# A change to a kernel

A Trainium2 kernel in Tile. Each change is traced through the code before it is run; then its result is given, and at the end why.

## The inputs

From the reference program:

~~~python
D_MODEL = 1024
BATCH = 1
SEQ = 512
DEPTH = 2
CHUNK = 64
Q_BLOCK = 128
ROPE_THETA = 10000.0
LN_EPS = 1e-5
RMS_EPS = 1e-6
A_HEADS = 8
A_HEAD_DIM = 64
IDX_HEADS = 4
IDX_DIM = 64
TOPK_MAX = 256
B_HEADS = 8
B_NOPE = 64
B_ROPE = 32
B_V = 64
B_Q_RANK = 384
B_KV_RANK = 256
C_HEADS = 16
C_HEAD_DIM = D_MODEL // C_HEADS
D_FF = 2816
CONV_WIDTH = 3
EVEN_IN_SIZES = (A_HEADS * A_HEAD_DIM, A_HEAD_DIM, A_HEAD_DIM, IDX_HEADS * IDX_DIM, IDX_DIM, IDX_HEADS, B_Q_RANK, B_KV_RANK, B_ROPE)
EVEN_IN_DIM = sum(EVEN_IN_SIZES)
EVEN_OUT_DIM = A_HEADS * A_HEAD_DIM + B_HEADS * B_V
N_EVEN = (DEPTH + 1) // 2
N_ODD = DEPTH // 2
DEEPNORM_ALPHA = (2 * DEPTH) ** 0.25
DEEPNORM_BETA = (8 * DEPTH) ** -0.25
kernel_name = 'hybrid_dsa_mla_stickbreak_convffn_deepnorm'
_drawn_inputs = setup_inputs
def setup_inputs(seed: int = 0) -> dict:
    key = jax.random.key(seed)
    ks = iter(jax.random.split(key, 23))
    D = D_MODEL
    def nrm(shape, scale):
        return jax.random.normal(next(ks), shape, jnp.float32) * scale
    x = nrm((BATCH, SEQ, D), 1.0)
    c = nrm((BATCH, D), 1.0)
    offsets = jax.random.randint(next(ks), (BATCH, 1), 0, 64, dtype=jnp.int32) * CHUNK
    positions = (offsets + jnp.arange(SEQ, dtype=jnp.int32)[None, :]).astype(jnp.int32)
    return {
        'x': x,
        'c': c,
        'positions': positions,
        'mod_w': nrm((DEPTH, D, 6 * D), 0.1 * D ** -0.5),
        'mod_b': nrm((DEPTH, 6 * D), 0.02),
        'ln_mix_g': 1.0 + nrm((DEPTH, D), 0.02),
        'ln_mix_b': nrm((DEPTH, D), 0.02),
        'ln_ffn_g': 1.0 + nrm((DEPTH, D), 0.02),
        'ln_ffn_b': nrm((DEPTH, D), 0.02),
        'ev_w_in': nrm((N_EVEN, D, EVEN_IN_DIM), D ** -0.5),
        'ev_idx_k_g': 1.0 + nrm((N_EVEN, IDX_DIM), 0.02),
        'ev_idx_k_b': nrm((N_EVEN, IDX_DIM), 0.02),
        'ev_q_norm_g': 1.0 + nrm((N_EVEN, B_Q_RANK), 0.02),
        'ev_kv_norm_g': 1.0 + nrm((N_EVEN, B_KV_RANK), 0.02),
        'ev_w_uq': nrm((N_EVEN, B_Q_RANK, B_HEADS * (B_NOPE + B_ROPE)), B_Q_RANK ** -0.5),
        'ev_w_ukv': nrm((N_EVEN, B_KV_RANK, B_HEADS * (B_NOPE + B_V)), B_KV_RANK ** -0.5),
        'ev_w_out': nrm((N_EVEN, EVEN_OUT_DIM, D), DEEPNORM_BETA * EVEN_OUT_DIM ** -0.5),
        'od_w_qkv': nrm((N_ODD, D, 3 * C_HEADS * C_HEAD_DIM), D ** -0.5),
        'od_w_out': nrm((N_ODD, C_HEADS * C_HEAD_DIM, D), DEEPNORM_BETA * (C_HEADS * C_HEAD_DIM) ** -0.5),
        'ffn_w_up': nrm((DEPTH, D, 2 * D_FF), D ** -0.5),
        'ffn_conv_w': nrm((DEPTH, CONV_WIDTH, D_FF), CONV_WIDTH ** -0.5),
        'ffn_conv_b': nrm((DEPTH, D_FF), 0.02),
        'ffn_w_down': nrm((DEPTH, D_FF, D), DEEPNORM_BETA * D_FF ** -0.5),
    }
def setup_inputs(seed=0):
    import zlib
    import numpy as np
    out = dict(_drawn_inputs(seed))
    spreads = {}
    factors = {'mod_b': 2.793,
     'ev_idx_k_g': 8.0,
     'ev_idx_k_b': 8.0,
     'ev_q_norm_g': 8.0,
     'ev_kv_norm_g': 8.0,
     'ffn_conv_b': 8.0}
    for name, (base, spread) in spreads.items():
        noise = np.random.default_rng([zlib.crc32(name.encode()), seed]).standard_normal(out[name].shape)
        drawn = base * np.exp(spread * noise) if base else spread * noise
        out[name] = __import__('jax').numpy.asarray(drawn.astype(out[name].dtype))
    for name, factor in factors.items():
        out[name] = (out[name] * factor).astype(out[name].dtype)
    return out
~~~

## The kernel

This version passes the check below. Parts that the changes do not touch are left out, as marked.

~~~python
import heapq
import math
from contextlib import ExitStack
import numpy as np
import concourse.bass as bass
import concourse.tile as tile
from concourse import mybir
from concourse._compat import with_exitstack
from concourse.masks import make_identity
F32 = mybir.dt.float32
F32R = mybir.dt.float32r
BF16 = mybir.dt.bfloat16
I32 = mybir.dt.int32
AF = mybir.ActivationFunctionType
ALU = mybir.AluOpType
PSUM = bass.MemoryType.PSUM
P = 128
D = 1024
S = 512
NT = S // P
KD = D // P
FF = 2816
NF = FF // P
AH, IH, BH, CH = 8, 4, 8, 16
ROUNDS = min(256, S // 4) // 8
ALPHA = 4.0 ** 0.25
LN_EPS = 1e-5
RMS_EPS = 1e-6
BIG = 1.0e30
NEG = -1.0e38
MARK = -3.0e38
B_SCALE = 96.0 ** -0.5
TWO_PI_PARTS = []
# ... lines 34 to 39 left out
MAGIC = 1.5 * 2.0 ** 23
PI_IN = 3.1415925
ENGINES = ("tensor", "vector", "scalar", "gpsimd", "sync")
WRITES = ("out", "accum_out")
DMA_RATE = 360.0
DMA_START = 1200.0
DMA_DONE = 980.0
DMA_AHEAD = 3000.0
PE_WINDOW = 4096.0 / 1.2
HOP = {
# ... lines 50 to 56 left out
TABLES = {
# ... lines 58 to 60 left out
PORT_WAITS = {"two ports": ("read", "write"), "two inputs": ("read",), "read": ("two ports", "two inputs"), "write": ("two ports",)}
# ... lines 62 to 64 left out
class Plan:
    def __init__(self, nc):
        self.nc = nc
        self.ops = []
        self.tiles = {}
        self.order = []
        self.table = None
        self.table_ops = []
        self.table_before = []
        self.bias = 0.0
        self.tol = 600.0
        for e in ENGINES:
            setattr(self, e, _Engine(self, e))
        self.either = _Either(self, -200.0)
        self.lazy = _Either(self, -1020.0)
    def tile(self, pool, shape, dt, tag, name, bufs):
        ap = pool.tile(shape, dt, tag=tag, name=name, bufs=bufs)
        free = 1
        for s in shape[1:]:
            free *= s
        nbytes = free * mybir.dt.size(dt)
        self.tiles[ap.tensor.name] = {"tag": tag, "bufs": bufs, "bytes": nbytes, "ops": 0, "log": [],
                                      "psum": pool is self.psum, "first": None}
        return ap
    def region(self, ap, t):
        size = mybir.dt.size(ap.dtype)
        dims = list(ap.ap)
        row = t["bytes"]
# ... lines 93 to 123 left out
        op.tiles = set()
        acc = []
# ... lines 126 to 141 left out
        for name, t, r, full, write in acc:
# ... lines 143 to 145 left out
        for name, t, r, full, write in acc:
# ... lines 147 to 172 left out
    def price(self, op):
        a, kw, fn = op.args, op.kw, op.fn
        op.nbytes = 0
        op.work = 0.0
# ... lines 177 to 182 left out
        srcs = [x for x in list(a[1:]) + list(kw.values()) if isinstance(x, bass.AP)]
        size = lambda x: math.prod(c for _, c in list(x.ap)[1:])
        psum = lambda x: self.tiles.get(x.tensor.name, {}).get("psum", False)
        if fn == "dma_start":
            op.nbytes = n * list(out.ap)[0][1] * mybir.dt.size(out.dtype)
            return 60.0 if op.eng == "sync" else 100.0
        if op.eng == "tensor":
            if fn == "transpose":
                op.work = 107.0
                return 109.0
            lhs, rhs = kw["lhsT"], kw["rhs"]
            op.work = size(rhs) * (1.6667 if lhs.dtype == F32 else 0.4167)
            if lhs.dtype == BF16:
                return max(op.work + 2.5, 56.0)
            if lhs.dtype == F32:
                return max(op.work + 2.5, size(lhs) * 1.6667)
            return max(op.work + (13.0 if size(lhs) > 64 else 7.0), size(lhs) * 0.859)
        if op.eng == "scalar":
            c = 0.833 * n + (50.0 if psum(srcs[0]) else 92.0)
            small = sum(1 for x in srcs[1:] if size(x) == 1)
            return c + 93.0 * small + (93.0 if kw.get("accum_out") is not None else 0.0)
        if op.eng == "vector":
            small = 61.0 * sum(1 for x in srcs[1:] if size(x) == 1) if fn in ("tensor_scalar", "scalar_tensor_tensor") and n > 1 else 0.0
            if fn in ("max", "match_replace", "bn_stats", "tensor_reduce", "bn_aggr"):
                n = max(size(srcs[-1] if fn != "tensor_reduce" else srcs[0]), n)
# ... lines 208 to 274 left out
        def wake(g):
            if head[g] < len(fifo[g]) and free[g]:
                for j in waiting.pop(fifo[g][head[g]], []):
                    offer(j)
# ... lines 279 to 282 left out
        def port_free(i, e):
            k = self.port(ops[i], e)
            return max((held.get(j, 0.0) for j in PORT_WAITS.get(k, ())), default=0.0)
# ... lines 286 to 288 left out
        def fill(e):
            while pend[e] and (pend[e][0][0] <= clock[e] or issued[pend[e][0][1]]):
                _, i = heapq.heappop(pend[e])
                if not issued[i]:
                    heapq.heappush(avail[e], (ops[i].prio, i))
            while avail[e] and issued[avail[e][0][1]]:
                heapq.heappop(avail[e])
        def worth(i, e):
            op = ops[i]
            if not op.alts:
                return True
            now = clock[e]
            mine = now + op.alts[e][3] + margin(op, e)
            for f, alt in op.alts.items():
                if f != e:
                    ahead = sum(cost_on(j, f) for p, j in avail[f] if p < op.prio and not issued[j])
                    if max(now, clock[f]) + ahead + alt[3] + margin(op, f) < mine:
                        return False
            return True
        def margin(op, e):
            return (op.gain if e == "gpsimd" else 0.0) + (960.0 if e == "vector" and op.first == "scalar" else 0.0)
        def cost_on(j, f):
            return ops[j].alts[f][3] if ops[j].alts else ops[j].cost
        window, busy, warm = [0], [0.0], [False]
        def pe_time(op):
            w = int(op.start // PE_WINDOW)
            while window[0] < w:
                if warm[0]:
                    warm[0] = busy[0] > 0.41 * PE_WINDOW
                else:
                    warm[0] = busy[0] > 0.76 * PE_WINDOW
                window[0] += 1
                busy[0] = 0.0
            t = op.cost if warm[0] else max(op.cost, 2.0 * op.work)
            busy[0] += op.work if warm[0] else 2.0 * op.work
            return t
# ... lines 325 to 398 left out
    def emit(self):
        for i in self.schedule():
            op = self.ops[i]
            getattr(getattr(self.nc, op.eng), op.fn)(*op.args, **op.kw)
class _Either:
    def __init__(self, plan, gain):
        self.plan, self.gain = plan, gain
    def add(self, *alts):
        op = self.plan.record(*alts[0])
        op.alts = {}
        for eng, fn, args, kw in alts:
            op.eng, op.fn, op.args, op.kw = eng, fn, args, kw
            op.alts[eng] = (fn, args, kw, self.plan.price(op))
        op.eng, op.fn, op.args, op.kw = alts[0]
        op.first, op.gain = op.eng, self.gain
        return op
    def scale(self, out, src, by):
        ts = ("tensor_scalar", (out, src, by, 0.0, ALU.mult, ALU.add), {})
        return self.add(("gpsimd", *ts), ("vector", *ts), ("scalar", "mul", (out, src, by), {}))
    def norm(self, x, mean, scale, bias):
        return self.add(
            ("scalar", "activation", (x, x, AF.Identity), {"bias": bias, "scale": scale}),
            ("vector", "tensor_scalar", (x, x, mean, scale, ALU.subtract, ALU.mult), {}))
    def square(self, out, src):
        tt = ("tensor_tensor", (out, src, src, ALU.mult), {})
        return self.add(("scalar", "activation", (out, src, AF.Square), {}), ("vector", *tt), ("gpsimd", *tt))
    def copy(self, out, src):
        return self.add(("scalar", "copy", (out, src), {}), ("vector", "tensor_copy", (out, src), {}))
    def __getattr__(self, fn):
        def call(*args, **kw):
            return self.add(("vector", fn, args, kw), ("gpsimd", fn, args, kw))
        return call
class Parts:
    def __init__(self, aps, width):
        self.aps, self.width = aps, width
    def __getitem__(self, key):
        rows, part, cols = key
        n, lo = divmod(cols.start, self.width)
        return self.aps[part][n][rows, lo:lo + cols.stop - cols.start]
class _Engine:
    def __init__(self, plan, eng):
        self.plan, self.eng = plan, eng
    def __getattr__(self, fn):
        def call(*args, **kw):
            return self.plan.record(self.eng, fn, args, kw)
        return call
@with_exitstack
def tile_trunk(ctx: ExitStack, tc: tile.TileContext, t: dict):
    nc = Plan(tc.nc)
    sb = ctx.enter_context(tc.tile_pool(name="sb", bufs=1))
    ps = ctx.enter_context(tc.tile_pool(name="ps", bufs=1, space=PSUM))
    nc.psum = ps
    count = [0]
    BUFS = {
# ... lines 453 to 455 left out
    def tl(tag, shape, dt=F32):
        count[0] += 1
        return nc.tile(sb, shape, dt, tag, f"{tag}_{count[0]}", BUFS[tag])
    def const(name, shape, dt=F32):
        return nc.tile(sb, shape, dt, name, name, 1)
    small_n = [0]
    def small(shape, dt=F32, tag="sm", bufs=8):
        count[0] += 1
        return nc.tile(sb, shape, dt, tag, f"{tag}_{count[0]}", bufs)
    BANKS = {"mm": 2, "sc": 3, "tr": 2, "md": 1}
    def bank(tag):
        count[0] += 1
        return nc.tile(ps, [P, S], F32, tag, f"{tag}_{count[0]}", BANKS[tag])
    def mm():
        return bank("mm")
    def hl():
        return tl("hl", [P, S], F32R)[:], tl("hl", [P, S], F32R)[:]
    def f32(ap):
        return ap.bitcast(F32)
    def mm3(out, terms, start=True, stop=True):
        n = len(terms)
        for i, (lh, ll, rh, rl) in enumerate(terms):
            nc.tensor.matmul(out, lhsT=lh, rhs=rh, start=start and i == 0, stop=False)
            nc.tensor.matmul(out, lhsT=lh, rhs=rl, start=False, stop=False)
            nc.tensor.matmul(out, lhsT=ll, rhs=rh, start=False, stop=stop and i == n - 1)
    def sub(eng, out, a, b):
        eng.tensor_tensor(out, a, b, ALU.subtract)
    def split(out_hi, out_lo, src, eng=nc.either):
        eng.copy(out_hi, src)
        sub(eng, out_lo, src, f32(out_hi))
    def split_ps(out_hi, out_lo, src):
        nc.scalar.copy(out_hi, src)
        sub(nc.vector, out_lo, src, f32(out_hi))
    def split_heads(tiles, src):
        for hh, x in enumerate(tiles):
            nc.scalar.copy(x[0:64, 0, :], src[64 * hh:64 * hh + 64, :])
        for hh, x in enumerate(tiles):
            nc.tensor.matmul(src[:], lhsT=minus(slice(0, 64), 1 - hh), rhs=x[0:64, 0, :], start=False, stop=True, skip_group_check=True)
        for hh, x in enumerate(tiles):
            nc.scalar.copy(x[0:64, 1, :], src[64 * hh:64 * hh + 64, :])
    def load_w(src, cols, eng=nc.lazy, tag="whl"):
        if tag == "whl":
            w = [tl(tag, [P, 2, S], F32R) for _ in range((cols + S - 1) // S)]
            w = Parts([[x[:, part, :] for x in w] for part in range(2)], S)
        else:
            n = 2 if tag == "hl" else 1
            shape = [P, S] if tag == "hl" else [P, D]
            w = Parts([[tl(tag, shape, F32R)[:] for _ in range(n)] for _ in range(2)], shape[1])
        for lo in range(0, cols, S):
            hi = min(lo + S, cols)
            raw = tl("raw", [P, S])
            nc.sync.dma_start(raw[:, :hi - lo], src(lo, hi))
            split(w[:, 0, lo:hi], w[:, 1, lo:hi], raw[:, :hi - lo], eng)
        return w
    def cols_of(src):
        return lambda lo, hi: src[:, lo:hi]
    ident = const("ident", [P, P])
    make_identity(tc.nc, ident)
    identb = const("identb", [P, P], BF16)
    nc.vector.tensor_copy(identb[:], ident[:])
    ones = const("ones", [P, P])
    nc.vector.memset(ones[:], 1.0)
    scr = tl("t2", [P, S])
    nc.gpsimd.memset(scr[:, 0:P], -1.0)
    nc.gpsimd.memset(scr[:, P:2 * P], -1.0)
    nc.gpsimd.affine_select(scr[:, P:2 * P], scr[:, P:2 * P], [[-1, P]], ALU.is_ge, 0.0, base=0, channel_multiplier=1)
    negs = const("negs", [P, 15, 64], F32R)
    nc.scalar.copy(negs[:, 0:4, :].rearrange("p a b -> p (a b)"), scr[:, 0:2 * P])
    negones = negs[:, 0:2, :].rearrange("p a b -> p (a b)")
    negtri = negs[:, 2:4, :].rearrange("p a b -> p (a b)")
    nc.gpsimd.memset(scr[:, 2 * P:3 * P], 0.0)
    nc.vector.tensor_scalar(scr[:, 3 * P:4 * P], ident[:], -1.0, None, ALU.mult)
    nc.scalar.copy(negs[:, 12:15, :].rearrange("p a b -> p (a b)"), scr[:, 5 * 64:8 * 64])
    minus = lambda rows, lo: negs[rows, 12 + lo:14 + lo, :].rearrange("p a b -> p (a b)")
    nhalf = const("nhalf", [P, 8])
    nc.vector.memset(nhalf[:], -0.5)
    halfpi = const("halfpi", [P, 1])
    nc.vector.memset(halfpi[:], math.pi / 2)
    cT = const("cT", [P, KD])
    nc.sync.dma_start(cT[:], t["cT"])
    ca = const("ca", [P, KD])
    nc.scalar.activation(ca[:], cT[:], AF.Silu)
    mbT = const("mbT", [P, 12, KD])
    lnT = const("lnT", [P, 8, KD])
    sm_in = const("sm_in", [P, 16])
    A_col = [const(f"A{i}", [P, KD]) for i in range(4)]
    B_col = [const(f"B{i}", [P, KD]) for i in range(4)]
    nc.scalar.dma_start(sm_in[:], t["sm_in"])
    nc.bias = 500.0
    posi = tl("mraw", [P, S], I32)
    nc.sync.dma_start(posi[:], t["pos"].broadcast_to((P, S)))
    posf = tl("mraw", [P, S])
    nc.vector.tensor_copy(posf[:], posi[:])
    tabs = []
    for i in range(2):
# ... lines 551 to 555 left out
        for part in TWO_PI_PARTS:
# ... lines 557 to 560 left out
        nc.scalar.activation(n[:], r[:], AF.Abs)
        nc.scalar.activation(tab[:, 0, :], n[:], AF.Sin, bias=halfpi[:], scale=-1.0)
        tabs.append(tab)
    nc.bias = 0.0
    h = tl("h", [P, KD, 2, S], F32R)
    first = [bank(g) for g in ["sc", "sc", "tr", "tr", "mm", "sc", "mm"]]
    cs = bank("md")
    MV_SPLIT = 6
    for k in range(KD):
        m0 = [tl("y", [P, 4, 256]) for _ in range(2)]
        for i in range(2):
            nc.sync.dma_start(m0[i][:], t["m0"][k, :, 4 * i:4 * i + 4, :])
        xa = tl("xres", [P, 2, S])
        xk = xa[:, 0, :]
        nc.sync.dma_start(xk, t["xT"][:, k, :])
        if k == 0:
            nc.scalar.dma_start(mbT[:], t["mbT"])
        w = load_w(cols_of(t["wina"][k]), 896)
        nc.bias = -150.0
        acc = xa[:, 1, :].rearrange("p (a b) -> p a b", a=2)
        row = lambda r: m0[r // 4][:, r % 4, :]
        for r in range(MV_SPLIT, 8):
            nc.scalar.mul(row(r), row(r), ca[:, r:r + 1])
            if r > MV_SPLIT:
                nc.gpsimd.tensor_tensor(acc[:, 1, :], row(r), acc[:, 1, :] if r > MV_SPLIT + 1 else row(MV_SPLIT), ALU.add)
        nc.vector.scalar_tensor_tensor(acc[:, 0, :], row(0), ca[:, 0:1], acc[:, 1, :], ALU.mult, ALU.add)
        for r in range(1, MV_SPLIT):
            nc.vector.scalar_tensor_tensor(acc[:, 0, :], row(r), ca[:, r:r + 1], acc[:, 0, :], ALU.mult, ALU.add)
        for i in range(2):
            nc.tensor.matmul(cs[:, 2 * k + i:2 * k + i + 1], lhsT=acc[:, 0, i * P:(i + 1) * P], rhs=ones[:, 0:1], start=True, stop=True)
        nc.vector.scalar_tensor_tensor(A_col[0][:, k:k + 1], cs[:, 2 * k + 1:2 * k + 2], 1.0, mbT[:, 1, k:k + 1], ALU.add, ALU.add)
        nc.vector.tensor_tensor(B_col[0][:, k:k + 1], cs[:, 2 * k:2 * k + 1], mbT[:, 0, k:k + 1], ALU.add)
        hk = tl("t2", [P, S])
        nc.vector.tensor_scalar(hk[:], xk, A_col[0][:, k:k + 1], B_col[0][:, k:k + 1], ALU.mult, ALU.add)
        split(h[:, k, 0, :], h[:, k, 1, :], hk[:])
        nc.bias = 0.0
        for n in range(7):
            c = slice(n * P, (n + 1) * P)
            mm3(first[n][:], [(w[:, 0, c], w[:, 1, c], h[:, k, 0, :], h[:, k, 1, :])], start=k == 0, stop=k == KD - 1)
    nc.sync.dma_start(lnT[:], t["lnT"])
    def rope(x1, x2, parts, evac=True):
        a, b, c, d = [tl("t2", [P, S]) for _ in range(4)]
        top = parts[-1][1]
        if evac:
            nc.either.copy(b[:], x1[:])
            nc.either.copy(c[:], x2[:])
        for lo, hi, tb in parts:
            rr = slice(lo, hi)
            cos, sin = tb[rr, 0, :], tb[rr, 1, :]
            if evac:
                nc.either.tensor_tensor(a[rr, :], b[rr, :], cos, ALU.mult)
                nc.either.tensor_tensor(d[rr, :], c[rr, :], sin, ALU.mult)
                nc.either.tensor_tensor(c[rr, :], c[rr, :], cos, ALU.mult)
                nc.either.tensor_tensor(b[rr, :], b[rr, :], sin, ALU.mult)
            else:
                nc.either.tensor_tensor(a[rr, :], x1[rr, :], cos, ALU.mult)
                nc.either.tensor_tensor(b[rr, :], x2[rr, :], sin, ALU.mult)
                nc.either.tensor_tensor(c[rr, :], x2[rr, :], cos, ALU.mult)
                nc.either.tensor_tensor(d[rr, :], x1[rr, :], sin, ALU.mult)
        if evac:
            b, d = d, b
        nc.either.tensor_tensor(a[:top, :], a[:top, :], b[:top, :], ALU.subtract)
        nc.either.tensor_tensor(c[:top, :], c[:top, :], d[:top, :], ALU.add)
        return a, c
    def stack_heads(r1, r2, out, scale=1.0):
        for pr in range(2):
            nat = tl("t2", [P, S])
# ... lines 628 to 640 left out
    iq = [hl(), hl()]
    stack_heads(r1, r2, iq)
    k12 = [tl("t2", [P, S]) for _ in range(2)]
    nc.scalar.copy(k12[0][:], first[2][:])
    nc.scalar.copy(k12[1][:], first[3][:])
    rk1, rk2 = rope(first[2], first[3], [(0, 64, tabs[0]), (64, P, tabs[1])])
    va = negs[:, 4:12, :].rearrange("p (a b) c -> p a b c", a=2)
    iwt = const("iwt", [P, NT, IH])
    ikn = tl("t2", [P, NT, 2, 32])
    mv = small([P, NT, 2], tag="mv4", bufs=1)
    kts = []
    for tp in range(2):
        kt = bank("sc")
        kts.append(kt)
        for j in range(2):
# ... lines 656 to 666 left out
    for tt in range(NT):
# ... lines 668 to 678 left out
    def dup_key(a, b):
        nat = tl("t2", [P, S])
        for i in range(2):
            nc.sync.dma_start(nat[64 * i:64 * i + 32, :], a)
            nc.sync.dma_start(nat[64 * i + 32:64 * i + 64, :], b)
        o = tl("qk", [P, 2, S], F32R)
        split(o[:, 0, :], o[:, 1, :], nat[:])
        return o
    ik = dup_key(ri1[0:32, :], ri2[0:32, :])
    def stacked_qk(outs, st, qs, key, n):
        for hh in range(2):
            nc.tensor.matmul(outs[hh], lhsT=st[hh][:, qs], rhs=key[:, 0, :n], start=True, stop=False)
        for hh in range(2):
            hr = slice(64 * hh, 64 * hh + 64)
            nc.tensor.matmul(outs[hh], lhsT=st[hh][hr, qs], rhs=key[hr, 1, :n], start=False, stop=True)
# ... lines 694 to 697 left out
    def evac_lat(i, o):
        nc.scalar.copy(lat[i], o[:])
    evac_lat(0, first[6])
    stack_heads(r1, r2, qa[0:2], 0.125)
    big_a = tl("row", [P, D])
    big_b = tl("row", [P, D])
    slots = {
        1: (big_a[:, 768:1024], big_b[:, 576:704]),
        2: (big_b[:, 0:384], big_b[:, 384:576]),
        3: (big_a[:, 0:512], big_a[:, 512:768]),
    }
    TOPK_BIAS, MOD_BIAS = 1500.0, 1560.0
    masks = []
    for b in range(1, NT):
        n = (b + 1) * P
        qs = slice(b * P, (b + 1) * P)
        score, mask = slots[b]
        mask = mask.bitcast(BF16)
        for pr in range(IH // 2):
            outs = [bank("sc" if pr == 0 else "tr") for _ in range(2)]
            stacked_qk([o[:, :n] for o in outs], iq[pr], qs, ik, n)
            for hh in range(2):
# ... lines 720 to 727 left out
        nc.bias = TOPK_BIAS
# ... lines 729 to 734 left out
        nc.bias = 0.0
        masks.append(mask)
    mask0 = nc.tile(sb, [P, P], BF16, "mask", "mask0", 1)
# ... lines 738 to 746 left out
    def proj(src, tag="mm"):
        w = load_w(cols_of(src), D)
        o = bank(tag)
        mm3(o[:], [(w[:, 0, k * P:(k + 1) * P], w[:, 1, k * P:(k + 1) * P], h[:, k, 0, :], h[:, k, 1, :]) for k in range(KD)])
        return o
    LATE_BANKS = ["mm", "mm", "md", "mm", "mm", "mm"]
    def lat_proj(i):
        o = proj(t["winb"][i - 1], LATE_BANKS[i - 1])
        evac_lat(i, o)
    def rms(idx, n_feat, scale=1.0):
        m = len(idx)
        sq = []
        col = bank("md")
        room = tl("y", [P, 2, S])
        room = [room[:, 0, :], room[:, 1, :], lat32[2][:, 1, :]]
        for j, i in enumerate(idx):
# ... lines 763 to 765 left out
            sq.append(q)
        for tt in range(NT):
            for j in range(m):
                nc.tensor.matmul(col[:, tt:tt + 1], lhsT=sq[j][:, tt * P:(tt + 1) * P], rhs=ones[:, 0:1], start=j == 0, stop=j == m - 1)
        rs = small([P, NT], tag="rs4", bufs=2)
        nc.vector.tensor_scalar(rs[:], col[:, :NT], 1.0 / n_feat, RMS_EPS, ALU.mult, ALU.add)
        nc.gpsimd.tensor_tensor(rs[:], rs[:], nhalf[:, :NT], ALU.pow)
        bc = bank("md")
        rbs = room[0]
        for tt in range(NT):
            rb = rbs[:, tt * P:(tt + 1) * P]
            nc.vector.tensor_scalar(rb, ones[:], rs[:, tt:tt + 1], scale, ALU.mult, ALU.mult)
            nc.tensor.matmul(bc[:, tt * P:(tt + 1) * P], lhsT=rb, rhs=ident[:], start=True, stop=True)
        out = tl("mraw", [P, S])
        nc.scalar.copy(out[:], bc[:])
        return out
    def late_queries():
        q2 = [proj(t["winb"][i], LATE_BANKS[i]) for i in (4, 5)]
        x = tl("y", [P, 2, S])
        for i in range(2):
            nc.either.copy(x[:, i, :], q2[i][:])
        return [x[:, i, :] for i in range(2)]
    nc.tol = 600.0
    for what in [3, 4, "k", 1, 2, "q", "p"]:
        if what in (1, 2, 3, 4):
# ... lines 791 to 801 left out
    nc.bias = 2300.0
    r1, r2 = rope(q2[0], q2[1], full64, False)
    stack_heads(r1, r2, qa[2:4], 0.125)
    nc.bias = 0.0
    mod_bank = ["md"]
    def mod_acc(l, part, half, init):
        shared = l == 0 and part in (2, 4)
        acc = tl("acc", [P, S])
        cols = slice(part * D + half * S, part * D + (half + 1) * S)
        if init:
            nc.gpsimd.memset(acc[:], 0.0)
            nc.sync.dma_start(acc[0:1, :], t["mod_b"][l:l + 1, cols])
        for r in range(KD):
            m = tl("mraw", [P, S])
            nc.sync.dma_start(m[:], t["mod_w"][l, r * P:(r + 1) * P, cols])
            if shared:
                if r == 0 and not init:
                    nc.lazy.scale(acc[:], m[:], ca[:, 0:1])
                else:
                    nc.lazy.scale(m[:], m[:], ca[:, r:r + 1])
                    nc.lazy.tensor_tensor(acc[:], acc[:], m[:], ALU.add)
            elif r == 0 and not init:
                nc.vector.tensor_scalar(acc[:], m[:], ca[:, 0:1], None, ALU.mult)
            else:
                nc.vector.scalar_tensor_tensor(acc[:], m[:], ca[:, r:r + 1], acc[:], ALU.mult, ALU.add)
        return acc
    def mod_cols(dst):
        l, sub_i = dst // 2, dst % 2
        lng, lnb = lnT[:, 2 * dst - 2, :], lnT[:, 2 * dst - 1, :]
        got = {}
        for what in (1, 0):
            part = 3 * sub_i + what
            c = small([P, KD], tag="mc", bufs=4)
            for half in range(2):
                acc = mod_acc(l, part, half, False)
                yield
                o = bank(mod_bank[0])
                for j in range(4):
                    nc.tensor.matmul(o[:, j:j + 1], lhsT=acc[:, j * P:(j + 1) * P], rhs=ones[:, 0:1], start=j == 0, stop=j == 3, skip_group_check=True)
                ks = slice(4 * half, 4 * half + 4)
                nc.vector.tensor_tensor(c[:, ks], o[:, :4], mbT[:, 6 * l + part, ks], ALU.add)
                yield
            got[what] = c
        sc, sh = got[1], got[0]
        nc.vector.tensor_scalar(sc[:], sc[:], 1.0, None, ALU.add)
        nc.vector.tensor_tensor(A_col[dst][:], sc[:], lng, ALU.mult)
        nc.vector.tensor_tensor(sc[:], sc[:], lnb, ALU.mult)
        nc.vector.tensor_tensor(B_col[dst][:], sc[:], sh[:], ALU.add)
    gates = {}
    def mod_gate(i):
        l, sub_i = i // 2, i % 2
        g = tl("gate", [P, D])
        gates[i] = g
        for half in range(2):
            acc = mod_acc(l, 3 * sub_i + 2, half, True)
            yield
            o = bank(mod_bank[0])
            nc.tensor.matmul(o[:], lhsT=ones[:], rhs=acc[:], start=True, stop=True)
            nc.scalar.activation(g[:, half * S:(half + 1) * S], o[:], AF.Identity, bias=ones[:, 0:1])
            yield
    def drain(gens):
        for g in gens:
            for _ in g:
                pass
    def chain(*gens):
        for g in gens:
            yield from g
    nc.tol = 0.0
    nc.bias = MOD_BIAS
    drain([mod_gate(0), mod_cols(1)])
    nc.bias = 0.0
    yT = [None] * 8
    y_tags = ["y"] * 8
    def ytile(k):
        if yT[k] is None:
            x = tl(y_tags[k], [P, 2, S], F32R)
            yT[k] = x[:, 0, :], x[:, 1, :]
        return yT[k]
    w = load_w(cols_of(t["wv"]), D)
    vb = []
    for tt in range(NT):
# ... lines 883 to 923 left out
    def values_pair(o, b, pts, parts):
        qs = slice(b * P, (b + 1) * P)
        for hh in (1, 0):
            out = o[:, qs] if hh else o[0:64, qs]
            mm3(out, [(vh, vl, pts[hh][0][:, j * P:(j + 1) * P], pts[hh][1][:, j * P:(j + 1) * P]) for j, (vh, vl) in enumerate(parts(hh)) if j <= b])
    for pr in range(4):
# ... lines 930 to 946 left out
        for b in range(NT):
# ... lines 948 to 950 left out
            for (q, kk), s_ps in zip(qk, sps):
                for pi, (qp, kp) in enumerate(((0, 0), (0, 1), (1, 0))):
                    nc.tensor.matmul(s_ps[:, :n], lhsT=q[0:96, qp, qs], rhs=kk[0:96, kp, :n], start=pi == 0, stop=False)
                nc.tensor.matmul(s_ps[:, n - P:n], lhsT=identb[:], rhs=mask0[:], start=False, stop=True)
            pts = {hh: softmax_transpose(sps[hh], n, b, None, hh) for hh in (0, 1)}
            values_pair(o, b, pts, lambda hh: [tuple(v[:, i, 128 * pr:128 * pr + (128 if hh else 64)] for i in range(2)) for v in vb])
        y = ytile(AH // 2 + pr)
        split_ps(y[0], y[1], o[:])
    va_parts = {
        0: [tuple(va[:, i, j, :] for i in range(2)) for j in range(NT)],
        1: [tuple(negs[:, 3 + 4 * i + j:5 + 4 * i + j, :].rearrange("p a b -> p (a b)") for i in range(2)) for j in range(NT)],
    }
    for pr in range(AH // 2):
        o = mm()
        for b in range(NT):
            n = (b + 1) * P
            qs = slice(b * P, (b + 1) * P)
            sps = [bank("sc"), bank("sc")]
            stacked_qk([x[:, :n] for x in sps], qa[pr], qs, ka, n)
            pts = {hh: softmax_transpose(sps[hh], n, b, masks[b], hh) for hh in (0, 1)}
# ... lines 971 to 973 left out
    def ln_rows(i):
        rows = []
        for what in range(2):
            r = tl("row", [P, D])
            nc.sync.dma_start(r[:], t["ln"][2 * i + what:2 * i + what + 1, :].broadcast_to((P, D)))
            if i < 3:
                nc.lazy.tensor_scalar(r[:], r[:], ALPHA, 0.0, ALU.mult, ALU.add)
            rows.append(r)
        return rows
    def token_sums(tt, now, before, T):
        (b12, b22), (b11, b21) = now, before
        ts_ = slice((tt - 2) * P, (tt - 1) * P)
        sub(nc.either, b11[:], b12[:], b11[:])
        split(T[1][0][:, :, ts_], T[1][1][:, :, ts_], b11[:])
        sub(nc.either, b12[:], b22[:], b12[:])
        split(T[3][0][:, :, ts_], T[3][1][:, :, ts_], b12[:])
        sub(nc.either, b11[:], b22[:], b11[:])
        split(T[2][0][:, :, ts_], T[2][1][:, :, ts_], b11[:])
        sub(nc.either, b21[:], b11[:], b21[:])
        split(T[4][0][:, :, ts_], T[4][1][:, :, ts_], b21[:])
    HF_TAGS = {(0, 0): "mraw", (0, 1): "mraw", (1, 0): "acc"}
    def ln_tile(i, tt, pss, x_in, rows, hn, xres, tags, hfs):
# ... lines 996 to 998 left out
        for half in range(2):
# ... lines 1000 to 1005 left out
        rs = small([P, 2], tag="rs", bufs=4)
# ... lines 1007 to 1010 left out
        for half in range(2):
# ... lines 1012 to 1022 left out
        for half in range(2):
# ... lines 1024 to 1027 left out
            for j in range(4):
# ... lines 1029 to 1032 left out
                else:
                    nc.scalar.activation(hf[:, j, :], tr[:, j * P:(j + 1) * P], AF.Identity, bias=b_, scale=a)
            ks = slice(4 * half, 4 * half + 4)
            split(hn[:, ks, 0, ts_], hn[:, ks, 1, ts_], hf[:])
            hfs.setdefault(tt, []).append(hf)
        if i % 2 == 0 and tt >= 2:
            if tt == 2:
                hfs["T"] = {k: [tl("y", [P, 4, 2 * P], F32R) for _ in range(2)] for k in (1, 3, 2, 4)}
            nc.bias = 670.0
            token_sums(tt, hfs[tt], hfs[tt - 2], hfs["T"])
            nc.bias = 0.0
        xn = tl("xres", [P, D])
        for half in range(2):
            c = slice(half * S, (half + 1) * S)
            nc.lazy.tensor_tensor(xn[:, c], r[half][:], rows[0][:, c], ALU.mult)
            nc.lazy.tensor_tensor(xn[:, c], xn[:, c], rows[1][:, c], ALU.add)
        xres[tt] = xn
    KEPT = [["hl", "hl", "V", "V", "qk", "qk", "whl"], ["V", "V", "qk", "qk", "whl", "whl", "whl"], ["hl", "hl", "qk", "qk", "whl"], ["V", "V", "qk", "qk", "whl", "whl", "whl"]]
    HALVES = [[(0, 1)], [(0, 1)], [(0, 1)], [(0,), (1,)]]
    def out_proj(i, src, acts, x_in, rows):
        nk = len(acts)
        hn = tl("h", [P, KD, 2, S], F32R) if i < 3 else None
# ... lines 1055 to 1058 left out
        def step(k, w, tt, halves=(0, 1)):
            ts_ = slice(tt * P, (tt + 1) * P)
            for half in halves:
                c = slice(half * S, (half + 1) * S)
                mm3(banks[tt, half][:], [(acts[k][0][:, ts_], acts[k][1][:, ts_], w[:, 0, c], w[:, 1, c])], start=k == 0, stop=k == nk - 1)
# ... lines 1064 to 1082 left out
        for tt in range(NT):
# ... lines 1084 to 1088 left out
    PLAIN = ((0, 2, 4, 6, 7, 10, 12, 14, 16, 19, 20), (2, 3, 6, 9, 14, 20, 21))
    W_TAGS = [None, "whl", "whl", "hl", "whl", "whl", "whl", "row"]
    def ffn_up(l, h, filler):
# ... lines 1092 to 1095 left out
        convT = nc.tile(sb, [P, NF, 4], F32, "conv", f"conv{l}", 1)
        nc.sync.dma_start(convT[:], t["convT"][:, l])
        Q = 2 * P
        def product(out, w, hs, start=True):
            for k in range(4):
                rh, rl = hs(k)
                wh, wl = w[0](k), w[1](k)
                for j, (x, y) in enumerate(((wh, rh), (wh, rl), (wl, rh))):
                    nc.tensor.matmul(out, lhsT=x, rhs=y, start=start and k == 0 and j == 0, stop=k == 3 and j == 2, skip_group_check=True)
        quarter = lambda kk, n: lambda k: (h[:, 4 * kk + k, 0, n * Q:(n + 1) * Q], h[:, 4 * kk + k, 1, n * Q:(n + 1) * Q])
        tsum = lambda n: lambda k: (T[n][0][:, k, :], T[n][1][:, k, :])
        def parts(slot, src):
            tag = W_TAGS[slot]
            if tag == "hl":
                w = hl()
            else:
                w = tl(tag, [P, 2, S], F32R)
                w = w[:, 0, :], w[:, 1, :]
            split(w[0], w[1], src)
            return [lambda k, x=x: x[:, k * P:(k + 1) * P] for x in w]
# ... lines 1116 to 1158 left out
        for f in range(NF):
# ... lines 1160 to 1188 left out
                nc.either.tensor_tensor(u[:, Q:2 * Q], x[:, Q:2 * Q], g[1], ALU.mult)
            us.append(u)
            if l or f % 2 == 0:
                next(filler, None)
        drain([filler])
        return us
    nc.either.gain, nc.lazy.gain = (390.0, -180.0)
    nc.tol = 300.0
    rows = ln_rows(0)
    x_in = []
    for tt in range(NT):
        x = tl("xres", [P, D])
        nc.sync.dma_start(x[:], t["x"][0, tt * P:(tt + 1) * P, :])
        for half in range(2):
            nc.lazy.tensor_scalar(x[:, half * S:(half + 1) * S], x[:, half * S:(half + 1) * S], ALPHA, 0.0, ALU.mult, ALU.add)
        x_in.append(x)
    h, xres = out_proj(0, t["w_out0"], yT, x_in, rows)
    us = ffn_up(0, h, chain(mod_gate(1), mod_cols(2)))
    rows = ln_rows(1)
    (h, _), xres = out_proj(1, t["wdown"][0], us, xres, rows)
    nc.either.gain, nc.lazy.gain = (500.0, 500.0)
# ... lines 1210 to 1215 left out
        cols = slice(2 * D + half * S, 2 * D + (half + 1) * S)
# ... lines 1217 to 1224 left out
        for tt in range(NT):
# ... lines 1226 to 1229 left out
    def stick_operands(pr):
        kp_ = proj(t["wqk"][8 + pr], "sc")
        qp = proj(t["wqk"][pr], "sc")
        KS = tl("qk", [P, 2, S], F32R)
# ... lines 1234 to 1237 left out
        QD = tl("qk", [P, 2, S], F32R)
        for lo in (0, 64):
            nc.scalar.mul(QD[lo:lo + 64, 0, :], qp[0:64, :], 0.125)
            nc.scalar.mul(QD[lo:lo + 64, 1, :], qp[64:P, :], 0.125)
        QL = tl("row", [P, 2, S], F32R)
        for hh in range(2):
            for lo, c0 in ((64 * hh, 0), (64 - 64 * hh, 2 * P)):
                rr = slice(lo, lo + 64)
                nc.vector.scalar_tensor_tensor(QL[rr, hh, c0:], qp[64 * hh:64 * hh + 64, c0:], 0.125, f32(QD[rr, hh, c0:]), ALU.mult, ALU.subtract)
        return KS, QD, QL
    scr = tl("t2", [P, S])
    nc.gpsimd.memset(scr[:, 0:P], -BIG)
    nc.gpsimd.affine_select(scr[:, 0:P], scr[:, 0:P], [[-1, P]], ALU.is_ge, 0.0, base=0, channel_multiplier=1)
    strict = nc.tile(sb, [P, P], BF16, "mask", "strict", 1)
    nc.vector.tensor_copy(strict[:], scr[:, 0:P])
    C, B1, B0, A1, A0 = range(5)
    GROUPS = [[(0, 2, 0), (1, 2, 256)], [(1, 1, 0), (1, 3, 384)], [(0, 1, 0), (0, 3, 384)], [(1, 0, 0)], [(0, 0, 0)]]
    Z_TAGS = ["md", "tr", "tr", "mm", "sc"]
    def stick_scores(KS, QD, QL):
        z = []
        for tag, grp in zip(Z_TAGS, GROUPS):
            b = bank(tag)
            z.append(b)
        for hh, _, c0 in GROUPS[C]:
# ... lines 1262 to 1276 left out
    AHEAD = 2
    def stick_softplus(z):
        xs, sp = [], []
        def finish(g):
            x = xs[g]
            nc.vector.scalar_tensor_tensor(x[:], z[g][:], 0.0, x[:], ALU.max, ALU.add)
            s = tl("hl", [P, S], F32R)
            lo = tl("t2", [P, S], F32R)
            split(s[:], lo[:], x[:])
            sp.append((s, lo))
# ... lines 1287 to 1297 left out
    def stick_weights(z, sp):
        CUMS = {
# ... lines 1300 to 1317 left out
    def stick_out(pr, av, vt):
        o = bank("mm")
        for hh in (1, 0):
            c0 = (pr % 4) * P
            vc = slice(c0, c0 + (P if hh else 64))
            out = o if hh else o[0:64, :]
            b, a = (B0, A0) if hh == 0 else (B1, A1)
            srcs = [(0, av[a], 0), (1, av[b], 0), (2, av[C], 256 * hh), (3, av[b], 384)]
            for j, x, c0 in srcs:
                n = S - j * P
                mm3(out[:, j * P:], [(vt[j][:, 0, vc], vt[j][:, 1, vc], x[0][:, c0:c0 + n], x[1][:, c0:c0 + n])], start=j == 0, stop=j == 3)
        y = ytile(pr)
        split_ps(y[0], y[1], o[:])
# ... lines 1331 to 1340 left out
        for _ in range(2):
            next(steps, None)
        av = stick_weights(z, sp)
        stick_out(pr, av, vt)
        if pr == 3:
            vt = vt_next
    nc.either.gain, nc.lazy.gain = (840.0, 410.0)
    nc.tol = 300.0
    drain([steps])
    rows = ln_rows(2)
    h, xres = out_proj(2, t["w_out1"], yT, xres, rows)
    us = ffn_up(1, h, mod_gate(3))
    rows = ln_rows(3)
    out_proj(3, t["wdown"][1], us, xres, rows)
    with tc.manual_schedule():
        nc.emit()
def lay_out(x, c, positions, mod_w, mod_b, ln_mix_g, ln_mix_b, ln_ffn_g, ln_ffn_b,
# ... lines 1358 to 1379 left out
    sm[:, 0] = np.tile(inv64, 4)
    sm[:, 1] = np.tile(inv32, 8)
# ... lines 1382 to 1386 left out
    sm[:, 6] = np.tile(np.repeat(np.float32([-1.0, 1.0]), 16), 4)
# ... lines 1388 to 1391 left out
    qa, ka, va, iq, ik, iw, cq, ckv, kr = [w[:, ofs[i]:ofs[i + 1]] for i in range(9)]
    z = lambda n: np.zeros((D, n), np.float32)
    half = lambda m, n, i: m.reshape(D, n, 2, 32)[:, :, i].reshape(D, n * 32)
# ... lines 1395 to 1399 left out
    tiles = lambda m, kd: cont(m.reshape(kd, P, m.shape[1] // P, P).transpose(2, 1, 0, 3).reshape(m.shape[1] // P, P, kd * P))
# ... lines 1401 to 1417 left out
def kernel(**inputs):
# ... lines 1419 to 1422 left out
    for name, a in lay_out(**inputs).items():
        arrays[f"in_{name}_dram"] = a
        aps[name] = nc.dram_tensor(f"in_{name}_dram", a.shape, mybir.dt.from_np(a.dtype), kind="ExternalInput").ap()
    aps["out"] = nc.dram_tensor("out_0_dram", (1, S, D), F32, kind="ExternalOutput").ap()
# ... lines 1427 to 1431 left out
~~~

## The check

Each version is built for the chip and then run in the instruction-level simulator with its race detector on. The run must end, and the outputs must be finite and agree with the reference within bounds. A version can fail by a data race, a semaphore race, a deadlock, NaN or inf, wrong values, a read of memory that it has not written, or a refusal by the build. The simulator fills memory that was never written with NaN and refuses most reads of bytes that still belong to an earlier tile. Tile gives a tile its slot at its first write; tiles of one tag take their slots in the order in which the code first writes them, while other ready work may be reordered; a deadlock over slots is found when the kernel is built.

## Change 1, to the kernel above

~~~diff
--- before.py
+++ after.py
@@ -15,6 +15,7 @@
 ALU = mybir.AluOpType
 PSUM = bass.MemoryType.PSUM
 P = 128
+COLS = 32
 D = 1024
 S = 512
 NT = S // P
@@ -75,8 +76,8 @@
         self.tol = 600.0
         for e in ENGINES:
             setattr(self, e, _Engine(self, e))
-        self.either = _Either(self, -200.0)
-        self.lazy = _Either(self, -1020.0)
+        self.either = _Either(self, 9000.0)
+        self.lazy = _Either(self, 9000.0)
     def tile(self, pool, shape, dt, tag, name, bufs):
         ap = pool.tile(shape, dt, tag=tag, name=name, bufs=bufs)
         free = 1
@@ -192,6 +193,9 @@
                 return 109.0
             lhs, rhs = kw["lhsT"], kw["rhs"]
             op.work = size(rhs) * (1.6667 if lhs.dtype == F32 else 0.4167)
+            if size(lhs) == COLS:
+                op.work /= P // COLS
+                return op.work + 2.5
             if lhs.dtype == BF16:
                 return max(op.work + 2.5, 56.0)
             if lhs.dtype == F32:
@@ -513,28 +517,29 @@
     make_identity(tc.nc, ident)
     identb = const("identb", [P, P], BF16)
     nc.vector.tensor_copy(identb[:], ident[:])
-    ones = const("ones", [P, P])
+    ones = const("ones", [P, 1])
     nc.vector.memset(ones[:], 1.0)
+    negs = const("negs", [P, 12, 64], F32R)
     scr = tl("t2", [P, S])
-    nc.gpsimd.memset(scr[:, 0:P], -1.0)
-    nc.gpsimd.memset(scr[:, P:2 * P], -1.0)
-    nc.gpsimd.affine_select(scr[:, P:2 * P], scr[:, P:2 * P], [[-1, P]], ALU.is_ge, 0.0, base=0, channel_multiplier=1)
-    negs = const("negs", [P, 15, 64], F32R)
-    nc.scalar.copy(negs[:, 0:4, :].rearrange("p a b -> p (a b)"), scr[:, 0:2 * P])
-    negones = negs[:, 0:2, :].rearrange("p a b -> p (a b)")
-    negtri = negs[:, 2:4, :].rearrange("p a b -> p (a b)")
-    nc.gpsimd.memset(scr[:, 2 * P:3 * P], 0.0)
-    nc.vector.tensor_scalar(scr[:, 3 * P:4 * P], ident[:], -1.0, None, ALU.mult)
-    nc.scalar.copy(negs[:, 12:15, :].rearrange("p a b -> p (a b)"), scr[:, 5 * 64:8 * 64])
-    minus = lambda rows, lo: negs[rows, 12 + lo:14 + lo, :].rearrange("p a b -> p (a b)")
+    nc.gpsimd.memset(scr[:, 0:2 * P], 0.0)
+    nc.vector.tensor_scalar(scr[:, 2 * P:3 * P], ident[:], -1.0, None, ALU.mult)
+    nc.scalar.copy(negs[:, 9:12, :].rearrange("p a b -> p (a b)"), scr[:, P + 64:3 * P])
+    nc.scalar.copy(negs[:, 0, :], scr[:, 0:64])
+    minus = lambda rows, lo: negs[rows, 9 + lo:11 + lo, :].rearrange("p a b -> p (a b)")
     nhalf = const("nhalf", [P, 8])
     nc.vector.memset(nhalf[:], -0.5)
     halfpi = const("halfpi", [P, 1])
     nc.vector.memset(halfpi[:], math.pi / 2)
     cT = const("cT", [P, KD])
     nc.sync.dma_start(cT[:], t["cT"])
-    ca = const("ca", [P, KD])
-    nc.scalar.activation(ca[:], cT[:], AF.Silu)
+    cab = const("cab", [P, KD, COLS])
+    nc.vector.memset(cab[:], 0.0)
+    nc.scalar.activation(cab[:, :, 0], cT[:], AF.Silu)
+    ca = cab[:, :, 0]
+    heads = const("heads", [P, 4])
+    nc.vector.memset(heads[:], 0.0)
+    for g in range(4):
+        nc.vector.memset(heads[COLS * g:COLS * g + 1, g:g + 1], 1.0)
     mbT = const("mbT", [P, 12, KD])
     lnT = const("lnT", [P, 8, KD])
     sm_in = const("sm_in", [P, 16])
@@ -565,7 +570,6 @@
     h = tl("h", [P, KD, 2, S], F32R)
     first = [bank(g) for g in ["sc", "sc", "tr", "tr", "mm", "sc", "mm"]]
     cs = bank("md")
-    MV_SPLIT = 6
     for k in range(KD):
         m0 = [tl("y", [P, 4, 256]) for _ in range(2)]
         for i in range(2):
@@ -577,19 +581,16 @@
             nc.scalar.dma_start(mbT[:], t["mbT"])
         w = load_w(cols_of(t["wina"][k]), 896)
         nc.bias = -150.0
-        acc = xa[:, 1, :].rearrange("p (a b) -> p a b", a=2)
-        row = lambda r: m0[r // 4][:, r % 4, :]
-        for r in range(MV_SPLIT, 8):
-            nc.scalar.mul(row(r), row(r), ca[:, r:r + 1])
-            if r > MV_SPLIT:
-                nc.gpsimd.tensor_tensor(acc[:, 1, :], row(r), acc[:, 1, :] if r > MV_SPLIT + 1 else row(MV_SPLIT), ALU.add)
-        nc.vector.scalar_tensor_tensor(acc[:, 0, :], row(0), ca[:, 0:1], acc[:, 1, :], ALU.mult, ALU.add)
-        for r in range(1, MV_SPLIT):
-            nc.vector.scalar_tensor_tensor(acc[:, 0, :], row(r), ca[:, r:r + 1], acc[:, 0, :], ALU.mult, ALU.add)
+        for r in range(KD):
+            g = r % 4
+            nc.tensor.matmul(cs[COLS * g:COLS * g + COLS, 0:256], lhsT=cab[:, r, :], rhs=m0[r // 4][:, g, :], start=r < 4, stop=r >= 4, skip_group_check=True)
+        rk = xa[:, 1, 0:256]
+        nc.scalar.copy(rk, cs[:, 0:256])
+        col = 256 + 2 * k
         for i in range(2):
-            nc.tensor.matmul(cs[:, 2 * k + i:2 * k + i + 1], lhsT=acc[:, 0, i * P:(i + 1) * P], rhs=ones[:, 0:1], start=True, stop=True)
-        nc.vector.scalar_tensor_tensor(A_col[0][:, k:k + 1], cs[:, 2 * k + 1:2 * k + 2], 1.0, mbT[:, 1, k:k + 1], ALU.add, ALU.add)
-        nc.vector.tensor_tensor(B_col[0][:, k:k + 1], cs[:, 2 * k:2 * k + 1], mbT[:, 0, k:k + 1], ALU.add)
+            nc.tensor.matmul(cs[:, col + i:col + i + 1], lhsT=rk[:, i * P:(i + 1) * P], rhs=ones[:, 0:1], start=True, stop=True, skip_group_check=True)
+        nc.vector.scalar_tensor_tensor(A_col[0][:, k:k + 1], cs[:, col + 1:col + 2], 1.0, mbT[:, 1, k:k + 1], ALU.add, ALU.add)
+        nc.vector.tensor_tensor(B_col[0][:, k:k + 1], cs[:, col:col + 1], mbT[:, 0, k:k + 1], ALU.add)
         hk = tl("t2", [P, S])
         nc.vector.tensor_scalar(hk[:], xk, A_col[0][:, k:k + 1], B_col[0][:, k:k + 1], ALU.mult, ALU.add)
         split(h[:, k, 0, :], h[:, k, 1, :], hk[:])
@@ -644,7 +645,7 @@
     nc.scalar.copy(k12[0][:], first[2][:])
     nc.scalar.copy(k12[1][:], first[3][:])
     rk1, rk2 = rope(first[2], first[3], [(0, 64, tabs[0]), (64, P, tabs[1])])
-    va = negs[:, 4:12, :].rearrange("p (a b) c -> p a b c", a=2)
+    va = negs[:, 1:9, :].rearrange("p (a b) c -> p a b c", a=2)
     iwt = const("iwt", [P, NT, IH])
     ikn = tl("t2", [P, NT, 2, 32])
     mv = small([P, NT, 2], tag="mv4", bufs=1)
@@ -706,7 +707,7 @@
         2: (big_b[:, 0:384], big_b[:, 384:576]),
         3: (big_a[:, 0:512], big_a[:, 512:768]),
     }
-    TOPK_BIAS, MOD_BIAS = 1500.0, 1560.0
+    TOPK_BIAS, MOD_BIAS = 1500.0, 200.0
     masks = []
     for b in range(1, NT):
         n = (b + 1) * P
@@ -774,7 +775,7 @@
         rbs = room[0]
         for tt in range(NT):
             rb = rbs[:, tt * P:(tt + 1) * P]
-            nc.vector.tensor_scalar(rb, ones[:], rs[:, tt:tt + 1], scale, ALU.mult, ALU.mult)
+            nc.vector.tensor_scalar(rb, ones[:].broadcast_to((P, P)), rs[:, tt:tt + 1], scale, ALU.mult, ALU.mult)
             nc.tensor.matmul(bc[:, tt * P:(tt + 1) * P], lhsT=rb, rhs=ident[:], start=True, stop=True)
         out = tl("mraw", [P, S])
         nc.scalar.copy(out[:], bc[:])
@@ -856,9 +857,54 @@
             acc = mod_acc(l, 3 * sub_i + 2, half, True)
             yield
             o = bank(mod_bank[0])
-            nc.tensor.matmul(o[:], lhsT=ones[:], rhs=acc[:], start=True, stop=True)
+            nc.tensor.matmul(o[:], lhsT=ones[:].broadcast_to((P, P)), rhs=acc[:], start=True, stop=True)
             nc.scalar.activation(g[:, half * S:(half + 1) * S], o[:], AF.Identity, bias=ones[:, 0:1])
             yield
+    def strips(o, l, part, at):
+        for r in range(KD):
+            for half in range(2):
+                m = tl("mraw", [P, S])
+                nc.sync.dma_start(m[:], t["mod_w"][l, r * P:(r + 1) * P, part * D + half * S:part * D + (half + 1) * S])
+                for i in range(2):
+                    g = 2 * half + i
+                    nc.tensor.matmul(o[COLS * g:COLS * g + COLS, at:at + 256], lhsT=cab[:, r, :], rhs=m[:, 256 * i:256 * i + 256], start=r == 0, stop=r == KD - 1, skip_group_check=True)
+    def first_cols():
+        lng, lnb = lnT[:, 0, :], lnT[:, 1, :]
+        o = bank("md")
+        for what in range(2):
+            strips(o, 0, 3 + what, 256 * what)
+        x = tl("acc", [P, S])
+        nc.scalar.copy(x[:], o[:])
+        o = bank("md")
+        for j in range(4):
+            nc.tensor.transpose(o[:, j * P:(j + 1) * P], x[:, j * P:(j + 1) * P], ident[:])
+        cols = o[:].rearrange("p (w a g r) -> p w g a r", w=2, a=2, r=COLS)[:, :, :, :, 0]
+        got = []
+        for what in range(2):
+            c = small([P, KD], tag="mc", bufs=4)
+            nc.vector.tensor_tensor(c[:].rearrange("p (g a) -> p g a", a=2), cols[:, what], mbT[:, 3 + what, :].rearrange("p (g a) -> p g a", a=2), ALU.add)
+            got.append(c)
+        sh, sc = got
+        nc.vector.tensor_scalar(sc[:], sc[:], 1.0, None, ALU.add)
+        nc.vector.tensor_tensor(A_col[1][:], sc[:], lng, ALU.mult)
+        nc.vector.tensor_tensor(sc[:], sc[:], lnb, ALU.mult)
+        nc.vector.tensor_tensor(B_col[1][:], sc[:], sh[:], ALU.add)
+    def first_gate():
+        o = bank("md")
+        strips(o, 0, 2, 0)
+        x = tl("acc", [P, S])
+        nc.gpsimd.memset(x[:, 0:256], 0.0)
+        for g in range(4):
+            nc.sync.dma_start(x[COLS * g:COLS * g + 1, 0:256], t["mod_b"][0:1, 2 * D + g * 256:2 * D + (g + 1) * 256])
+        nc.vector.tensor_tensor(x[:, 0:256], o[:, 0:256], x[:, 0:256], ALU.add)
+        gate = tl("gate", [P, D])
+        gates[0] = gate
+        for half in range(2):
+            o = bank("md")
+            for i in range(2):
+                g = 2 * half + i
+                nc.tensor.matmul(o[:, 256 * i:256 * i + 256], lhsT=heads[:, g:g + 1].broadcast_to((P, P)), rhs=x[:, 0:256], start=i == 0, stop=i == 1, skip_group_check=True)
+            nc.scalar.activation(gate[:, half * S:(half + 1) * S], o[:], AF.Identity, bias=ones[:, 0:1])
     def drain(gens):
         for g in gens:
             for _ in g:
@@ -868,7 +914,8 @@
             yield from g
     nc.tol = 0.0
     nc.bias = MOD_BIAS
-    drain([mod_gate(0), mod_cols(1)])
+    first_gate()
+    first_cols()
     nc.bias = 0.0
     yT = [None] * 8
     y_tags = ["y"] * 8
@@ -958,7 +1005,7 @@
         split_ps(y[0], y[1], o[:])
     va_parts = {
         0: [tuple(va[:, i, j, :] for i in range(2)) for j in range(NT)],
-        1: [tuple(negs[:, 3 + 4 * i + j:5 + 4 * i + j, :].rearrange("p a b -> p (a b)") for i in range(2)) for j in range(NT)],
+        1: [tuple(negs[:, 4 * i + j:2 + 4 * i + j, :].rearrange("p a b -> p (a b)") for i in range(2)) for j in range(NT)],
     }
     for pr in range(AH // 2):
         o = mm()
@@ -1038,7 +1085,7 @@
         if i % 2 == 0 and tt >= 2:
             if tt == 2:
                 hfs["T"] = {k: [tl("y", [P, 4, 2 * P], F32R) for _ in range(2)] for k in (1, 3, 2, 4)}
-            nc.bias = 670.0
+            nc.bias = 100.0
             token_sums(tt, hfs[tt], hfs[tt - 2], hfs["T"])
             nc.bias = 0.0
         xn = tl("xres", [P, D])
@@ -1192,7 +1239,7 @@
                 next(filler, None)
         drain([filler])
         return us
-    nc.either.gain, nc.lazy.gain = (390.0, -180.0)
+    nc.either.gain, nc.lazy.gain = (2000.0, -180.0)
     nc.tol = 300.0
     rows = ln_rows(0)
     x_in = []
@@ -1248,6 +1295,11 @@
     scr = tl("t2", [P, S])
     nc.gpsimd.memset(scr[:, 0:P], -BIG)
     nc.gpsimd.affine_select(scr[:, 0:P], scr[:, 0:P], [[-1, P]], ALU.is_ge, 0.0, base=0, channel_multiplier=1)
+    nc.gpsimd.memset(scr[:, P:3 * P], -1.0)
+    nc.gpsimd.affine_select(scr[:, 2 * P:3 * P], scr[:, 2 * P:3 * P], [[-1, P]], ALU.is_ge, 0.0, base=0, channel_multiplier=1)
+    nc.scalar.copy(negs[:, 1:5, :].rearrange("p a b -> p (a b)"), scr[:, P:3 * P])
+    negones = negs[:, 1:3, :].rearrange("p a b -> p (a b)")
+    negtri = negs[:, 3:5, :].rearrange("p a b -> p (a b)")
     strict = nc.tile(sb, [P, P], BF16, "mask", "strict", 1)
     nc.vector.tensor_copy(strict[:], scr[:, 0:P])
     C, B1, B0, A1, A0 = range(5)
@@ -1344,7 +1396,7 @@
         stick_out(pr, av, vt)
         if pr == 3:
             vt = vt_next
-    nc.either.gain, nc.lazy.gain = (840.0, 410.0)
+    nc.either.gain, nc.lazy.gain = (9000.0, 410.0)
     nc.tol = 300.0
     drain([steps])
     rows = ln_rows(2)
~~~

### Trace

1. Hunks in order.
- `_Either` gains, a `price` branch, `MOD_BIAS`, `nc.bias`, later gains: plan priorities and engine choice only.
- `ones` shrinks to [P, 1]; `negs` to [P, 12, 64] with slot 0 zero and `minus` in slots 9 to 11; new `cab` [P, 8, 32] and `heads` [P, 4].
- k loop: the mat-vec moves to TensorE in `cs` (tag md), columns 0:256 and 256+2k.
- `va` moves to slots 1:9; `va_parts[1]` is shifted by 3.
- `rms`, `mod_gate`: `ones[:].broadcast_to((P, P))`.
- New `strips`, `first_cols`, `first_gate` (tags md, mraw, acc, mc, gate) replace `mod_gate(0)`, `mod_cols(1)`.
- `negones`, `negtri` are written late into slots 1:5.

2. `negs`. `scr[:, 0:256]` is zeroed and `scr[:, 256:384]` gets -ident. The copy of `scr[:, P + 64:3 * P]` reads columns 192:384: 64 zeros, then -ident, 192 columns into slots 9 to 11. `minus(rows, 1)` is slots 10:12 = -ident; `minus(rows, 0)` is slots 9:11 = zeros and the first half of -ident, the old content at a shifted index. Every column read is written. `va_parts[1]` at i=0, j=0 reads slots 0:2, slot 0 holding zeros; at i=1, j=3 slots 7:9. The left half feeds output partitions 0:64, which `values_pair` overwrites for hh=0 with a fresh `start`. `negones` overwrites `va` after its last read in program order, within one tracked tile.

3. Engine writes into `heads`. `memset(heads[32g:32g+1, g:g+1])` starts at partitions 0, 32, 64, 96, each a quadrant start, after the full zero memset. `cab` is zeroed, then `activation(cab[:, :, 0], ...)` writes column 0 with a step of 32 elements. `ca[:, r:r+1]` is still an fp32 [P, 1] pointer. Both tiles are fully written before any read.

4. k loop, by hand. r=0..3 write `cs[32g:32g+32, 0:256]` with `start=True`; r=4..7 add onto the same quadrant with `rhs=m0[1][:, g, :]` and `lhsT=cab[:, r, :]`. Does the start of g=1 clear g=0? The Trainium skill, PSUM — Partial Sum Buffer, states that a first matmul clears bits only over the bank and the quadrants it writes, so the four groups are independent. Row 32g holds c_g·row_g + c_{g+4}·row_{g+4} summed over partitions; the other 31 rows are zero because `cab` columns 1:32 are zero. `rk` copies all 128 partitions; the `ones` matmul then sums the four rows: the full sum over r. Its `start=True` over 128 partitions clears all bits, after the strip groups ended; k+1 opens again with starts. k=7 uses columns 270 and 271, inside 512. Output start partitions are 0, 32, 64, 96, which the Trainium skill, TensorE: Matmul & The Clock Gate, lists as valid column tile positions. All are the same row group, so the row-tile bank hazard does not arise. ScalarE and VectorE readers share the tile `cs`, which Tile serializes per bank.

5. `strips` in `first_cols`. what=0: part 3, columns 0:256, r=0 starts each quadrant, r=1..7 add. g = 2·half+i covers features 256g..256g+255. what=1: part 4, columns 256:512; its r=0 starts clear the bits of the whole bank per quadrant. Is the first group finished? All 32 matmuls of what=0 come earlier in program order and MATMULs complete in order on TensorE, but `emit` issues in `schedule()` order. The regions differ in columns, so the ordering rests on `record` and on the mraw slots. Those lines are left out. The printed facts: each `m` is a new mraw tile, first written in code order, with few slots. With bufs of two or more, the tile for what=1, r=0, half 0 can be loaded while what=0, r=7, half 1 is pending; those touch quadrants 0,1 against 2,3. Quadrant 0 of what=0, r=7 uses the tile two earlier, loaded sooner on the same queue and of lower program index, so the plan has it ready first. An inversion is unlikely, not excluded by a printed line.

6. Transposes in `first_cols`. `x[32g, 256w + c]` holds feature 256g+c. Block j = 2w+a, after transposing: `o[p, 128j + q] = x[q, 128j + p]`; with q = 32g + r and r=0 this is feature 256g+128a+p, so k = 2g+a. The rearrange `(w a g r)` has strides 256, 128, 32, 1 with g = 4; `cols[:, what]` is [p, g, a], matching `(g a)` of `c` and `mbT`. `got` = [part 3, part 4] = `sh, sc`, as `mod_cols` had part 3+what with what=1 as scale. `lnT` rows 0, 1 equal 2·dst−2, 2·dst−1 for dst=1. One PSUM input per VectorE op; the fp32 transposes do not accumulate. The md tag has one slot: the first `o` is released by `nc.scalar.copy(x[:], o[:])`, which needs only an acc slot.

7. `first_gate`. `x[:, 0:256]` is zeroed, rows 32g receive `mod_b` columns 2048+256g onward, then `o[:, 0:256]` is added; all 128 partitions of `o` were written by the strips. Columns 256:512 of `x` are never read. `heads[:, g]` broadcast selects row 32g and copies it to all 128 output partitions. i=0 starts and clears the bank; i=1 with `start=False` finds clear bits on columns 256:512 and overwrites. The order is safe either way only if i=0 issues first; both wait on the same `x`, and i=0 has the lower index. The +1 bias matches `mod_gate`. acc slots: `x` of the gate is released after its four matmuls, before `first_cols` needs one, so no cycle is visible; BUFS is left out.

8. Broadcast operands. `ones[:].broadcast_to((P, P))` is a step-0 free dimension on an SBUF read. As `lhsT` it loads one column 128 times; the TensorE page bounds the column step only for fast weight load, a range containing 0, and that mode is off for fp32. Whether the builder accepts a step of 0 on fp32 weights, the Trainium skill does not say. How `region` handles a step of 0 is left out. If the left-out lines used `ones` wider than one column, indexing would fail; the printed uses are all `[:, 0:1]` or broadcast.

9. Engine choice and space. A gain of 9000 is a margin against gpsimd, so work moves to VectorE and ScalarE, both able to read PSUM. A new schedule changes slot order; lines deciding it are left out. SBUF, by tensor size before padding: `ones` −508 B, `negs` −768 B, `cab` +992 B, `heads` +16 B: a net shrink.

10. Weighing. No fault is certain from the printed lines: indices, bits and first writes close in steps 2 to 7. Possible faults, by order met: a build refusal of the step-0 `lhsT` or of fp32 column tiles at partition 96; a slot deadlock from the new priorities; wrong values from reordered starts in `strips`. The riskiest new access is the four-quadrant accumulation in `cs`, closed by `start=r < 4` on disjoint quadrants. The forecast is a pass.

Verdict before the run: it passes the check (chance of passing: 62 in 100).

### Result

The version passed the check. It also gave the right result on a Trainium2 chip.

## Why change 1 passed

A near version failed with a data race:

~~~text
PsumBankConflict: PSUM bank conflict (core 0): PE WRITE(md_274_359) and the earlier PE WRITE(md_274_359) both use PSUM bank 7, partitions 0-31, and nothing orders them: the earlier instruction is PE instruction #620 and engine PE is only synchronized with PE instructions through #608. PSUM collision: two Tensor Engine matmuls from different row tiles (stationary operands at SBUF partitions 0 and 32, tiling mode 32x128) write the same PSUM bank quadrant (partitions 0-127 and 0-127) without ordering. The PE array runs different row tiles of one tiling mode concurrently; on trn2 this is NRT error 1004 (PSUM_COLLISION) at 4 or more fp32 columns per matmul and silently wrong sums at 1-2 columns.
[cut]
~~~

From that version to this one:

~~~diff
--- before.py
+++ after.py
@@ -537,4 +537,8 @@
     nc.scalar.activation(cab[:, :, 0], cT[:], AF.Silu)
     ca = cab[:, :, 0]
+    heads = const("heads", [P, 4])
+    nc.vector.memset(heads[:], 0.0)
+    for g in range(4):
+        nc.vector.memset(heads[COLS * g:COLS * g + 1, g:g + 1], 1.0)
     mbT = const("mbT", [P, 12, KD])
     lnT = const("lnT", [P, 8, KD])
@@ -899,6 +903,6 @@
             o = bank("md")
             for i in range(2):
-                rr = slice(COLS * (2 * half + i), COLS * (2 * half + i + 1))
-                nc.tensor.matmul(o[:, 256 * i:256 * i + 256], lhsT=ones[rr, 0:1].broadcast_to((COLS, P)), rhs=x[rr, 0:256], start=True, stop=True, skip_group_check=True)
+                g = 2 * half + i
+                nc.tensor.matmul(o[:, 256 * i:256 * i + 256], lhsT=heads[:, g:g + 1].broadcast_to((P, P)), rhs=x[:, 0:256], start=i == 0, stop=i == 1, skip_group_check=True)
             nc.scalar.activation(gate[:, half * S:(half + 1) * S], o[:], AF.Identity, bias=ones[:, 0:1])
     def drain(gens):
~~~

The easiest place to break was the broadcast in `first_gate`, where two matmuls write the two halves of one `bank("md")`. The near version picked row 32g by slicing: `lhsT=ones[rr, 0:1].broadcast_to((COLS, P))`, `rhs=x[rr, 0:256]`. For half 0, `rr` is 0:32 for i=0 and 32:64 for i=1, which matches the message: stationary operands at SBUF partitions 0 and 32, tiling mode 32x128, both writing partitions 0-127 of bank 7. Disjoint columns do not help.

The rule stands in the message and in the Trainium skill, PSUM — Partial Sum Buffer: two TensorE writes from different row tiles of one tiling mode into one bank and quadrant collide, with error 1004 from 4 fp32 columns per matmul; these have 256. The two agree.

This version selects by value: `lhsT=heads[:, g:g + 1].broadcast_to((P, P))` with `rhs=x[:, 0:256]`. Both operands span all 128 partitions from partition 0, so no second row tile exists, and the one-hot column of `heads` keeps row 32g. The full-height read is defined because `x[:, 0:256]` is zeroed and `strips` writes all four quadrants. `start=i == 0` clears the bank's bits once, so i=1 overwrites columns 256:512. The simulator passed, and the chip run gave the right result.

The trace in hindsight. Step 7 traced `first_gate` for values and bits but never asked whether its two matmuls share a row tile; step 4 tested that hazard only for `cs`, and step 10 named `cs` as the riskiest access.

Step 9's count holds by tensor size before padding: "`cab` +992 B, `heads` +16 B: a net shrink". `cab` is 8·32·4 = 1024 B against 32 B for `ca`, so +992 holds, and −508 −768 +992 +16 = −268 B; that sum is right. 

Steps 5, 7, 8 and 9 rested on left-out lines. The result settles that the step-0 fp32 `lhsT` and column tiles at partition 96 build and run, no slot deadlock arises, and the starts in `strips` issue in a working order.

To carry over. When a change adds several matmuls that write one PSUM bank and quadrant, compare the start partition and height of each `lhsT` and `rhs`: slices at different 32-row offsets in one tiling mode are different row tiles and collide even on disjoint columns, unless something orders them.
